# A change to a kernel

A Trainium2 kernel in raw Bass. Each change is traced through the code before it is run; then its result is given, and at the end why.

## The inputs

From the reference program:

~~~python
D_MODEL = 1024
BATCH = 1
SEQ = 256
DEPTH = 2
N_MIXERS = 2
N_HEADS = 16
HEAD_DIM = D_MODEL // N_HEADS
Q_BLOCK = 128
CONV_WIDTH = 3
D_FF = 4 * D_MODEL
PLE_DIM = 256
N_ATTN = (DEPTH + 1) // 2
N_CONV = DEPTH // 2
RMS_EPS = 1e-6
NEG_INF = -1e30
CHUNK = 64
N_A_LAYERS = DEPTH // 2
N_B_LAYERS = DEPTH - N_A_LAYERS
RWKV_HEAD = 64
RWKV_HEADS = D_MODEL // RWKV_HEAD
DECAY_LORA = 64
A_LORA = 64
GATE_LORA = 160
LNX_EPS = 64e-5
DA_HEAD_DIM = 64
DA_HEADS = D_MODEL // (2 * DA_HEAD_DIM)
DA_V_DIM = 2 * DA_HEAD_DIM
ROPE_DIM = DA_HEAD_DIM // 4
ROPE_THETA = 500000.0
SUBLN_EPS = 1e-5
D_FF_2 = ((8 * D_MODEL + 3 * 256 - 1) // (3 * 256)) * 256
NORM_EPS = 1e-6
_drawn_inputs = setup_inputs
def setup_inputs(seed=0):
    out = dict(first_inputs(seed))
    for name, value in second_inputs(seed + 1).items():
        if name != "x":
            out[name + "_2"] = value
    return out
def setup_inputs(seed=0):
    import zlib
    import numpy as np
    out = dict(_drawn_inputs(seed))
    spreads = {}
    factors = {'g_mix_2': 6.025,
     'g_ffn_2': 40.462,
     'rw_w1_2': 24.266,
     'rw_w2_2': 23.449,
     'rw_a0_2': 6.699,
     'rw_k_k_2': 123.078,
     'rw_k_a_2': 4.032,
     'rw_lnx_w_2': 200.0,
     'rw_lnx_b_2': 200.0,
     'kv_g_2': 200.0,
     'k_norm_g_2': 200.0,
     'da_q_norm_g_2': 200.0,
     'da_lam_q1_2': 4.24,
     'da_lam_k1_2': 3.249,
     'da_lam_q2_2': 46.01,
     'da_lam_k2_2': 8.0,
     'da_subln_g_2': 200.0,
     'rw_w0_2': 3.651}
    for name, (base, spread) in spreads.items():
        noise = np.random.default_rng([zlib.crc32(name.encode()), seed]).standard_normal(out[name].shape)
        drawn = base * np.exp(spread * noise) if base else spread * noise
        out[name] = __import__('jax').numpy.asarray(drawn.astype(out[name].dtype))
    for name, factor in factors.items():
        out[name] = (out[name] * factor).astype(out[name].dtype)
    return out
~~~

## The kernel

This version passes the check below. Parts that the changes do not touch are left out, as marked.

~~~python
import concourse.bass as bass
from concourse import mybir
import math
import numpy as np
F32 = mybir.dt.float32
F32R = mybir.dt.float32r
ALU = mybir.AluOpType
ACT = mybir.ActivationFunctionType
AX = mybir.AxisListType
D = 1024
S = 256
NH = 16
NCHUNK_LOG = 5
# ... lines 14 to 44 stand in the diff
    c[:, C_CM:C_CM + 128] = np.where(q > r, np.float32(NEG), 0)
    c[:, C_DM:C_DM + 128] = np.where((q // 64) > (r // 64), np.float32(NEG), 0)
    c[:, C_TRI:C_TRI + 128] = r <= q
    c[:, C_ONE:C_ONE + 128] = 1.0
    inv = np.power(np.float32(500000.0), -np.arange(0, 16, 2, dtype=np.float32) / np.float32(16))
    ang = np.arange(256, dtype=np.float32)[:, None] * inv[None, :].astype(np.float32)
    c[:, C_COS:C_COS + 16] = np.cos(ang).reshape(2, 128, 8).transpose(1, 0, 2).reshape(128, 16)
    c[:, C_SIN:C_SIN + 16] = np.sin(ang).reshape(2, 128, 8).transpose(1, 0, 2).reshape(128, 16)
    return c
class Eng:
    def __init__(self, sem):
        self.sem, self.n, self.ops, self.seen = sem, 0, [], {}
    def wait(self, *toks):
        for t in toks:
            if t is None:
                continue
            if isinstance(t, list):
                self.wait(*t)
                continue
            sem, val = t
            if self.seen.get(sem.name, 0) < val:
                self.seen[sem.name] = val
                self.ops.append(lambda e, sem=sem, val=val: e.wait_ge(sem, val))
    def go(self, fn, *toks):
        self.wait(*toks)
        self.ops.append(fn)
    def do(self, fn, *toks):
        self.wait(*toks)
        self.n += 1
        self.ops.append(lambda e: fn(e).then_inc(self.sem, 1))
        return (self.sem, self.n)
    def play(self, e):
        for f in self.ops:
# ... lines 78 to 86 stand in the diff
        @block.sync
        def _(e):
            sp.play(e)
        @block.gpsimd
        def _(e):
            po.play(e)
        @block.scalar
        def _(e):
            ac.play(e)
        @block.vector
        def _(e):
            ve.play(e)
# ... lines 99 to 105 stand in the diff
    def at(name, where, shape, dt=F32):
        return nc.alloc_sbuf_tensor_at(name, shape, dt, offset=where)
    def place(nbytes):
        o = off[0]
        off[0] += (nbytes + 31) // 32 * 32
        assert off[0] <= end, (off[0], end)
# ... lines 112 to 118 left out
    def sem(name):
        sem_n[0] += 1
        return nc.alloc_semaphore(name)
    PS = nc.alloc_psum_tensor("PS", [128, 4096], F32)
    def bank(b, lo=0, hi=512, p0=0, p1=128):
        return PS[p0:p1, b * 512 + lo:b * 512 + hi]
    pe, ve, ac, po, sp = (Eng(sem(f"s_{x}")) for x in ("pe", "ve", "ac", "po", "sp"))
    ctx["engines"] = (pe, ve, ac, po, sp)
# ... lines 127 to 130 left out
    CC = sb("CC", [128, C_N])
# ... lines 132 to 134 left out
    X = sb("X", [128, 2, D])
# ... lines 136 to 144 left out
    def small(lo, n=1):
        return SM[:, lo:lo + n]
    s_stage = [sem(f"s_st{i}") for i in range(NSTAGE)]
    s_par = [sem(f"s_pr{i}") for i in range(NPAR)]
    s_misc = [0]
    def dma_once(dst, src, *toks, eng=None):
        s_misc[0] += 1
        s = sem(f"s_m{s_misc[0]}")
        (eng or sp).go(lambda e: e.dma_start(dst, src).then_inc(s, 16), *toks)
        return (s, 16)
# ... lines 155 to 157 left out
    def u(src, cols=1024, p0=0, p1=128, gain=None):
# ... lines 159 to 197 left out
        for _ in range(FG[-1] // 128):
# ... lines 199 to 238 left out
    def prow(src, n=1024):
# ... lines 240 to 253 left out
    def par_load():
# ... lines 255 to 258 left out
        src, n = params[i]
        sp.go(lambda e: e.dma_start(PR[i % NPAR][:, 0:n], src.partition_broadcast(128)).then_inc(s_par[i % NPAR], 16),
# ... lines 261 to 272 left out
    def unit_load():
# ... lines 274 to 290 left out
        else:
            src = parts[0][3]
            dst = t[p0:p1, 0:cols]
            if len(src.shape) == 3:
                dst = dst.rearrange("p (k n) -> p k n", k=src.shape[1])
            sp.go(lambda e: e.dma_start(dst, src).then_inc(s, 16))
# ... lines 297 to 299 left out
    def unit_split():
# ... lines 301 to 307 left out
        _, p0, p1, cols = units[i]
# ... lines 309 to 337 left out
    def mm(o, l, r, start, stop, skip=True):
        pe.go(lambda e: e.matmul(o, l, r, start=start, stop=stop, skip_group_check=skip))
    def mm_t(o, l, r, start, stop, skip=True):
        return pe.do(lambda e: e.matmul(o, l, r, start=start, stop=stop, skip_group_check=skip))
# ... lines 342 to 347 left out
    def tr_t(o, i):
        return pe.do(lambda e: e.transpose(o, i, ID))
    def kind_a(xs, kbs, banks, first=True, last=True, xt=None, end=False):
# ... lines 351 to 355 left out
        if end:
            cut = sum(len(g) for g in groups) - 3
# ... lines 358 to 389 left out
    for _ in range(NPAR):
# ... lines 391 to 400 left out
    po.wait(t_cc, t_mh, t_mhw)
    bfree = {b: None for b in range(8)}
# ... lines 403 to 405 left out
    xtok = [t_x, t_x]
# ... lines 407 to 412 left out
    def transpose_split(src, stok, m, banks, xs, outf=None, *toks):
# ... lines 414 to 416 left out
        for n in range(2):
# ... lines 418 to 420 left out
            if outf is None:
                ps = bank(banks[n]).rearrange("p (b t) -> p b t", b=4)
# ... lines 423 to 427 left out
        if outf is not None:
            ps = PS[:, banks[0] * 512:banks[0] * 512 + 1024].rearrange("p (b t) -> p b t", b=8)
# ... lines 430 to 468 left out
        bfree[b] = r
# ... lines 470 to 476 left out
    def add_norm(p, banks, tok, src=None, pw=None):
        g, gt, gi = p
        for m in range(2):
            if src is None:
                o = [bank(banks[2 * m + n]) for n in range(2)]
            else:
                o = [src[:, m, n * 512:n * 512 + 512] for n in range(2)]
# ... lines 484 to 490 left out
            if src is None:
# ... lines 492 to 494 left out
            if pw is None:
                a = ve.do(lambda e, q=q, sqc=sqc: e.scalar_tensor_tensor(q, sqc[0], D * 1e-6, sqc[1], ALU.add, ALU.add), A1)
            else:
                s4 = S4[:, m:m + 1]
                a = ve.do(lambda e, q=q, sqc=sqc, s4=s4: e.scalar_tensor_tensor(q, sqc[0], sqc[1], s4, ALU.add, ALU.mult), A1, pw)
                a = ve.do(lambda e, q=q: e.tensor_scalar(q, q, D * 1e-6, None, ALU.add), a)
            a = po.do(lambda e, q=q: e.tensor_tensor(q, q, MH, ALU.pow), a)
# ... lines 502 to 508 left out
            for n in range(2):
                xx = X[:, m, n * 512:n * 512 + 512]
                d.append(ve.do(lambda e, xx=xx, xs=xs, q=q, n=n: e.scalar_tensor_tensor(xx, xs[n], q, xx, ALU.mult, ALU.add), a, V0, V1))
            xparts[m] = ([d[0]], [d[1]])
            xn_free[m] = d[1]
            xtok[m] = d[1]
# ... lines 515 to 520 stand in the diff
        E = [ar(f"E{diff}{i}", 6, [128, 384], F32, 1536 * i) for i in range(4)]
        PT = [ar(f"PT{diff}{i}", 7, [128, 384], F32, 1536 * i) for i in range(3)]
        PC = [ar(f"PC{diff}{i}", *((7, [128, 384], F32, 1536 * (3 + i)) if i < 2 else (6, [128, 384], F32, 6144))) for i in range(3)]
        NM = small(0, 32)
        RS = small(32, 32)
        RI = small(64, 32)
        NL = small(96, 32)
# ... lines 528 to 531 left out
        def scores(h):
# ... lines 533 to 537 left out
            for qb in range(2):
                n = 128 * (qb + 1)
                o = bank(b, 128 * qb, 128 * qb + n)
                mm(o, q[:, qb * 128:(qb + 1) * 128], k[:, 0:n], True, False)
                if aug is not None:
                    mm(o, aug[0][:, h, qb * 128:(qb + 1) * 128], aug[1][:, h, 0:n], False, False)
                st[h] = mm_t(bank(b, 128 * qb + n - 128, 128 * qb + n), IDR[:, :], MR[:, :], False, True)
        def softmax(h):
            b = h % 4
            a = ve.do(lambda e: e.tensor_reduce(NM[:, 2 * h:2 * h + 1], bank(b, 0, 128), AX.X, ALU.max, negate=True), st[h])
            a = ve.do(lambda e: e.tensor_reduce(NM[:, 2 * h + 1:2 * h + 2], bank(b, 128, 384), AX.X, ALU.max, negate=True))
            for qb in range(2):
                c0, c1 = 128 * qb, 128 * qb + 128 * (qb + 1)
                x = ac.do(lambda e, c0=c0, c1=c1, qb=qb: e.activation(
                    E[h % 4][:, c0:c1], bank(b, c0, c1), ACT.Exp, bias=NM[:, 2 * h + qb:2 * h + qb + 1],
# ... lines 553 to 556 left out
            if diff and h % 2:
                z = ve.do(lambda e: e.tensor_scalar(NL[:, 2 * h:2 * h + 2], RI[:, 2 * h:2 * h + 2], NLAM, None, ALU.mult), y)
                j = h // 2
                for qb in range(2):
                    c0, c1 = 128 * qb, 128 * qb + 128 * (qb + 1)
# ... lines 562 to 564 left out
                for qb in range(2):
                    c0, c1 = 128 * qb, 128 * qb + 128 * (qb + 1)
# ... lines 567 to 571 left out
        def flip(j):
            b = 4 + j % 2
            src = PC[j % 3] if diff else E[j % 4]
# ... lines 575 to 588 left out
        per = 4 if diff else 8
# ... lines 590 to 653 left out
    bfree[4] = a
# ... lines 655 to 660 left out
    po.wait(o1, o2)
# ... lines 662 to 667 left out
    def evac_b(dst, banks, tok, scale, *toks):
        a = ac.do(lambda e: e.activation(dst[:, 0:4, :], PS[:, banks[0] * 512:banks[0] * 512 + 1024].rearrange("p (b t) -> p b t", b=4),
                                         ACT.Copy, scale=scale), tok, *toks)
        b = ve.do(lambda e: e.tensor_scalar(dst[:, 4:8, :], PS[:, banks[2] * 512:banks[2] * 512 + 1024].rearrange("p (b t) -> p b t", b=4),
                                            scale, None, ALU.mult), tok, *toks)
# ... lines 673 to 677 left out
    def evac_a(dst, banks, tok, *toks, scaled=False):
        sc = small(500) if scaled else 1.0
        a = ac.do(lambda e: e.activation(dst[:, 0, :], PS[:, banks[0] * 512:banks[0] * 512 + 1024], ACT.Copy, scale=sc), tok[0], *toks)
        if scaled:
            b = ve.do(lambda e: e.tensor_scalar(dst[:, 1, :], PS[:, banks[2] * 512:banks[2] * 512 + 1024], small(501), None, ALU.mult), tok[1], *toks)
        else:
            b = ve.do(lambda e: e.tensor_copy(dst[:, 1, :], PS[:, banks[2] * 512:banks[2] * 512 + 1024]), tok[1], *toks)
        bfree[banks[0]] = bfree[banks[1]] = a
        bfree[banks[2]] = bfree[banks[3]] = b
# ... lines 687 to 700 left out
    last_pe = (pe.sem, pe.n)
    xt = [transpose_split(ON[:, m, :], ro[m], m, (2 * m, 2 * m + 1), XS[0], None, xfree[0]) for m in range(2)]
    q = xt[1]
    jk_free[0] = last_pe
    xn_free[0] = xn_free[1] = last_pe
    wait_banks([4, 5, 6, 7])
    xfree[1] = q
# ... lines 708 to 713 stand in the diff
    hx_free = [None, None]
    hr_free = [None]
    emb = []
    def mlp(layer, po_):
        xt, rt = raw_t(0)
# ... lines 719 to 722 left out
        lt = dma_once(PTT[:, :, :], A["pT"][layer].rearrange("(k p) t -> p k t", p=128), xtok)
# ... lines 724 to 728 left out
        def act(g, tok):
            xh, xl = HX[g % 2]
            ts = []
            for z in range(2):
                ps = PS[:, z * 1024:z * 1024 + 1024].rearrange("p (b t) -> p b t", b=4)
                bs = slice(4 * z, 4 * z + 4)
                a = ac.do(lambda e, ps=ps, bs=bs: e.activation(R[:, bs, :], ps, ACT.Relu), tok, hr_free[0])
                b = ve.do(lambda e, ps=ps, bs=bs: e.scalar_tensor_tensor(HU[:, bs, :], ps, 0.0, R[:, bs, :], ALU.max, ALU.mult), a)
                bfree[2 * z] = bfree[2 * z + 1] = b
                c = ac.do(lambda e, bs=bs: e.activation(xh[:, bs, :], HU[:, bs, :], ACT.Copy), b, hx_free[g % 2])
                d = po.do(lambda e, bs=bs: e.tensor_tensor(xl[:, bs, :], HU[:, bs, :], xh[:, bs, :].bitcast(F32), ALU.subtract), b, c, hx_free[g % 2])
# ... lines 740 to 759 left out
        emb.append(kind_a((PH, PL), range(2), (0, 1, 2, 3)))
        add_norm(po_, (4, 5, 6, 7), t, pw=pw)
        rt_free[0] = xtok[1]
    def ple(i, pp):
        SG, EE = ar(f"SG{i}", 6, [128, 2, D]), ar(f"EE{i}", 7, [128, 2, D])
# ... lines 765 to 770 left out
        for m in range(2):
            a = ac.do(lambda e, m=m: e.activation(SG[:, m, :], PS[:, 2048 + m * 1024:2048 + m * 1024 + 1024], ACT.Sigmoid, scale=small(500 + m)), tg[m], hr_free[0], rt)
            b = ve.do(lambda e, m=m: e.tensor_tensor(EE[:, m, :], PS[:, m * 1024:m * 1024 + 1024], SG[:, m, :], ALU.mult), a)
            bfree[4 + 2 * m] = bfree[5 + 2 * m] = a
            bfree[2 * m] = bfree[2 * m + 1] = b
            ts.append(b)
        rt_free[0] = a
        hr_free[0] = ts[1]
# ... lines 779 to 785 stand in the diff
    CG = ar("CG", 6, [128, 8, S])
    ZP = ar("ZP", 7, [128, 8, S])
    ZC = ar("ZC", 8, [128, 8, S])
    ZB = ar("ZB", 9, [128, 8, S])
    wait_banks([0, 1, 2, 3])
# ... lines 791 to 793 left out
    rt_free[0] = (ve.sem, ve.n)
    wait_banks([4, 5, 6, 7])
    t = kind_b(XS[0], range(8), (4, 5, 6, 7))
    zt = []
    for z in range(2):
        bs = slice(4 * z, 4 * z + 4)
        ps = PS[:, 2048 + z * 1024:2048 + z * 1024 + 1024].rearrange("p (b t) -> p b t", b=4)
        b = ve.do(lambda e, ps=ps, bs=bs: e.tensor_tensor(ZP[:, bs, :], ps, CG[:, bs, :], ALU.mult), t, a, hr_free[0])
        bfree[4 + 2 * z] = bfree[5 + 2 * z] = b
    sb8 = SBT[:, :].unsqueeze(1).to_broadcast([128, 8, S])
    for _ in range(2):
        b = ve.do(lambda e: e.tensor_tensor(ZP[:, :, :], ZP[:, :, :], sb8, ALU.mult), b, tsb)
    tz = b
    for j in range(8):
        w = [small(208 + 8 * k + j) for k in range(3)]
        c1 = ac.do(lambda e, j=j, w=w: e.activation(ZC[:, j, :], ZP[:, j, :], ACT.Copy, scale=w[2]), tz, t_cw, hx_free)
        c2 = ve.do(lambda e, j=j, w=w: e.scalar_tensor_tensor(ZC[:, j, 1:S], ZP[:, j, 0:S - 1], w[1], ZC[:, j, 1:S], ALU.mult, ALU.add), c1, t_cw)
        c3 = ve.do(lambda e, j=j, w=w: e.scalar_tensor_tensor(ZC[:, j, 2:S], ZP[:, j, 0:S - 2], w[0], ZC[:, j, 2:S], ALU.mult, ALU.add), c2)
    c3 = ve.do(lambda e: e.tensor_tensor(ZC[:, :, :], ZC[:, :, :], sb8, ALU.mult), c3)
# ... lines 813 to 817 left out
    for z in range(2):
        bs = slice(4 * z, 4 * z + 4)
        ps = PS[:, z * 1024:z * 1024 + 1024].rearrange("p (b t) -> p b t", b=4)
        b = ve.do(lambda e, ps=ps, bs=bs: e.tensor_tensor(ZB[:, bs, :], ps, ZC[:, bs, :], ALU.mult), t, c3, hx_free)
        bfree[2 * z] = bfree[2 * z + 1] = b
        c = ac.do(lambda e, bs=bs: e.activation(XS[1][0][:, bs, :], ZB[:, bs, :], ACT.Copy), b, xfree[1])
        dd = ve.do(lambda e, bs=bs: e.tensor_tensor(XS[1][1][:, bs, :], ZB[:, bs, :], XS[1][0][:, bs, :].bitcast(F32), ALU.subtract), c, xfree[1])
        q += [c, dd]
    hr_free[0] = dd
    hx_free[0] = hx_free[1] = dd
    pe.wait(q)
    wait_banks([4, 5, 6, 7])
# ... lines 830 to 837 stand in the diff
    HH = ar("HH", 7, [128, 8, S])
    XI = ar("XI", 8, [128, 8, S])
    z0 = ve.do(lambda e: e.memset(HT[:, :, 0:1], 0.0), hr_free[0], xend)
    def to_ht(m, ps, t):
        cs = slice(1 + m * 128, 1 + m * 128 + 128)
        if m == 0:
            return ac.do(lambda e: e.activation(HT[:, :, cs], ps, ACT.Copy), t, hr_free[0], xend)
        return ve.do(lambda e: e.tensor_copy(HT[:, :, cs], ps), t, hr_free[0], xend)
    th = norm_t(param(), 0, 0, to_ht)
    t_hh = [ve.do(lambda e, bs=bs: e.tensor_tensor(HH[:, bs, :], HT[:, bs, 0:S], HT[:, bs, 1:S + 1], ALU.subtract), th, z0, xend)
            for bs in (slice(0, 4), slice(4, 8))]
    xi_free = [xend, xend]
    XM = XS + [(ar("XH2", 9, [128, 8, S], F32R), ar("XL2", 10, [128, 8, S], F32R))]
    xfree.append(xend)
    def mix(i, xs_i, eng=ve):
        xh, xl = XM[xs_i]
        r = []
        for g in range(2):
            bs = slice(4 * g, 4 * g + 4)
            for j in range(4 * g, 4 * g + 4):
                t = ve.do(lambda e, j=j: e.scalar_tensor_tensor(XI[:, j, :], HH[:, j, :], small(256 + 8 * i + j), HT[:, j, 1:S + 1],
                                                                ALU.mult, ALU.add), t_hh[g], t_mu, xi_free[g])
            a = ac.do(lambda e, bs=bs: e.activation(xh[:, bs, :], XI[:, bs, :], ACT.Copy), t, xfree[xs_i])
            r.append((g, bs, a))
# ... lines 862 to 864 left out
    SG, AG, GG = ar("SGR", 9, [128, 2, D]), ar("AGR", 10, [128, 2, D]), ar("GGR", 11, [128, 2, D])
# ... lines 866 to 872 left out
    KN = ar("KN", 12, [128, 2, D])
    KK = ar("KK", 13, [128, 2, D])
# ... lines 875 to 878 left out
    m1 = mix(1, 1)
# ... lines 880 to 888 left out
    pe.wait(m1, xend)
# ... lines 890 to 899 left out
    bfree[4], bfree[5] = a, b
# ... lines 901 to 906 left out
    for kk in range(2):
        i, h, l = take()
        for k4 in range(4):
            k = 4 * kk + k4
            for o in range(2):
                c0 = k4 * 160 + 32 * o
# ... lines 913 to 926 left out
    for which in range(2):
# ... lines 928 to 930 left out
        tt = []
# ... lines 932 to 937 left out
        dst = (SG, AG)[which]
# ... lines 939 to 951 left out
    tt = [None, None]
    for z2, (src, kp, hl_) in enumerate((((GH, GL), (0, 128), (h, l)), ((GH2, GL2), (96, 128), (h2, l2)))):
# ... lines 954 to 997 left out
        bfree[b4] = t_pp
# ... lines 999 to 1002 left out
    RN = ar("RN", 5, [128, 2, D])
# ... lines 1004 to 1015 left out
        bfree[b4] = t_px
    wait_banks([0])
    pe.wait(t_pp)
    for p in range(8):
        for m in range(2):
            t = mm_t(bank(0, p * 4 + 2 * m, p * 4 + 2 * m + 2), PP[:, m, p * 128:p * 128 + 128], CC[:, 63:128:64], True, True)
    PE_ = small(384, 32)
    t_pe = ve.do(lambda e: e.tensor_copy(PE_, bank(0, 0, 32)), t)
    bfree[0] = t_pe
    rkp, rkt, rki = param()
    BO = small(352, 32)
# ... lines 1027 to 1029 left out
    tb_ = ve.do(lambda e: e.tensor_tensor(AG[:, :, :], AG[:, :, :], PI[:, :, :], ALU.mult), t_b, t_pi)
    kind_a(XM[0], range(3, 4), (4, 5, 6, 7), first=False, last=False)
    tk_ = ve.do(lambda e: e.tensor_tensor(KN[:, :, :], KN[:, :, :], PI[:, :, :], ALU.mult), t_pi, a)
    kind_a(XM[0], range(4, 5), (4, 5, 6, 7), first=False, last=False)
    tr_ = ve.do(lambda e: e.tensor_tensor(RN[:, :, :], RN[:, :, :], PP[:, :, :], ALU.mult), t_pp, a)
    ta_ = ve.do(lambda e: e.scalar_tensor_tensor(KK[:, :, :], KK[:, :, :], -1.0, PX[:, :, :], ALU.mult, ALU.mult), t_px, t_b)
# ... lines 1036 to 1040 left out
    t_bo = ve.do(lambda e: e.tensor_reduce(BO, hd(TT), AX.X, ALU.add), a)
    VN = ar("VN", 6, [128, 2, D])
    ev = evac_a(VN, (4, 5, 6, 7), tvv, m3)
    nat_ready = [tb_, tk_, tr_, ta_, t_bo]
    Ra, Aa, Ba, Ka = RN, KK, AG, KN
    allp = [t for t in (tvv[1], trr[1], t)]
    free_slots = {0: [0, 1, 2, 3], 1: [4, 7, 8, 9]}
    class Set:
        pass
    sets = []
    for s in range(2):
        Z_ = Set()
        Z_.s = s
        sl = free_slots[s]
        def cut(name, j, extra, shape):
            return ar(f"{name}_{s}", sl[j], shape, F32, extra)
# ... lines 1057 to 1064 stand in the diff
        Z_.WZ = cut("WZ", 3, 0, [128, 4, 128])
        Z_.QT = cut("QT", 3, 2048, [128, 256])
# ... lines 1067 to 1187 stand in the diff
            for c in range(4):
                m, cc = c // 2, c % 2
                q = 2 * m + hl
                h = 2 * p + hl
# ... lines 1192 to 1198 stand in the diff
                q = 2 * m + hl
                h = 2 * p + hl
# ... lines 1201 to 1225 stand in the diff
        while gens:
            for g in list(gens):
                try:
                    next(g)
                except StopIteration:
                    gens.remove(g)
# ... lines 1232 to 1234 left out
    def finish(d, toks):
        def cols(x):
            return x[:, :, 256 * d:256 * d + 256].rearrange("p m (h v) -> p m h v", v=64)
        def row(x):
            return x[:, 256 * d:256 * d + 256].unsqueeze(1).to_broadcast([128, 2, 256])
        def st(base):
            return small(base, 32).rearrange("p (m h) -> p m h", m=2)[:, :, 4 * d:4 * d + 4]
        def b64(x):
            return x.unsqueeze(3).to_broadcast([128, 2, 4, 64])
        y, y2 = cols(Ra), Ra[:, :, 256 * d:256 * d + 256]
        yq = KK[:, :, 256 * d:256 * d + 256]
        mu, vr, bo = st(416), st(448), st(352)
        bv = po.do(lambda e: e.tensor_tensor(cols(VN), cols(VN), b64(bo), ALU.mult), toks, t_bo)
        a = ve.do(lambda e: e.tensor_reduce(mu, y, AX.X, ALU.add), toks)
        yield
        a = ve.do(lambda e: e.tensor_scalar(mu, mu, 1.0 / 64, None, ALU.mult), a)
        yield
        a = ve.do(lambda e: e.tensor_tensor(y, y, b64(mu), ALU.subtract), a)
        yield
        b = ac.do(lambda e: e.activation(yq, y2, ACT.Square), a)
        c = ve.do(lambda e: e.tensor_reduce(vr, cols(KK), AX.X, ALU.add), b)
        yield
        c = ve.do(lambda e: e.tensor_scalar(vr, vr, 1.0 / 64, 64e-5, ALU.mult, ALU.add), c)
        mh = MHW[:, 0:8].rearrange("p (m h) -> p m h", m=2)
        c = po.do(lambda e: e.tensor_tensor(vr, vr, mh, ALU.pow), c)
        yield
        c = ve.do(lambda e: e.tensor_tensor(y, y, b64(vr), ALU.mult), c)
        yield
        c = ve.do(lambda e: e.tensor_tensor(y2, y2, row(lw), ALU.mult), c, lwt)
        yield
        c = ve.do(lambda e: e.tensor_tensor(y2, y2, row(lb), ALU.add), c, lbt)
        yield
# ... lines 1267 to 1278 stand in the diff
    jk_free[0] = scan_done
    wait_banks([4, 5, 6, 7])
    t = kind_a(XS[0], range(8), (4, 5, 6, 7), xt=res, end=True)
    xfree[0] = xfree[1] = t[1]
    def add_plain(banks, tok, scaled=False):
        for m in range(2):
            d_ = []
            for n in range(2):
                x_, o_ = X[:, m, n * 512:n * 512 + 512], bank(banks[2 * m + n])
                if scaled:
                    d_.append(ve.do(lambda e, x_=x_, o_=o_, m=m: e.scalar_tensor_tensor(x_, o_, small(500 + m), x_, ALU.mult, ALU.add), tok[m]))
                else:
                    d_.append(ve.do(lambda e, x_=x_, o_=o_: e.tensor_tensor(x_, x_, o_, ALU.add), tok[m]))
                bfree[banks[2 * m + n]] = d_[n]
# ... lines 1293 to 1298 stand in the diff
        xt, rt = raw_t(0)
        tsb = row_scale(rt, 4)
        pe.wait(xt)
        hx = {}
        R = HR[0]
        def act(g, tok):
            nb = FG[g] // 128
            xh, xl = HX[g % 2]
            gp = PS[:, 0:nb * 256].rearrange("p (b t) -> p b t", b=nb)
            up = PS[:, nb * 256:2 * nb * 256].rearrange("p (b t) -> p b t", b=nb)
            sb = SBT[:, :].unsqueeze(1).to_broadcast([128, nb, S])
# ... lines 1310 to 1315 left out
            c = ac.do(lambda e: e.activation(xh[:, 0:nb, :], HU[:, 0:nb, :], ACT.Copy), b, hx_free[g % 2])
# ... lines 1317 to 1330 left out
                xfree[0] = t
            act(g, t)
            if g:
                down(g - 1)
        t = down(len(FG) - 1)
# ... lines 1336 to 1341 stand in the diff
    tl = []
    for n, nm in enumerate(("da_lam_q1_2", "da_lam_k1_2", "da_lam_q2_2", "da_lam_k2_2")):
        tl.append(dma_once(LQ[:, n, :], A[nm][0].partition_broadcast(128), fdone))
    QG = ar("QG", 8, [128, 3, 128], F32, 1024)
    tl.append(dma_once(QG[:, 0, 0:64], A["k_norm_g_2"].partition_broadcast(128), fdone))
    tl.append(dma_once(QG[:, 1, 0:64], A["da_q_norm_g_2"][0].partition_broadcast(128), fdone))
    tl.append(dma_once(QG[:, 2, :], A["da_subln_g_2"][0].partition_broadcast(128), fdone))
    NLAM = LM[:, 4:5]
    ve.wait(tl)
    for j in range(2):
        a = ve.do(lambda e, j=j: e.tensor_tensor(LQ[:, 2 * j, :], LQ[:, 2 * j, :], LQ[:, 2 * j + 1, :], ALU.mult), t_cw)
        a = ve.do(lambda e, j=j: e.tensor_reduce(LM[:, j:j + 1], LQ[:, 2 * j, :], AX.X, ALU.add), a)
# ... lines 1354 to 1364 left out
    def qk_rope(tok, banks, gi, scale, DT):
        e1 = evac_a(QK, banks, tok, qk_free[0], scaled=True)
        NQ = small(464 - 208, 32)
        b = [ac.do(lambda e, m=m: e.activation(QS[:, m, :], QK[:, m, :], ACT.Square), e1, qk_free[0]) for m in range(2)]
        c = ve.do(lambda e: e.tensor_reduce(NQ, hd(QS), AX.X, ALU.add), b)
        c = rstd(NQ, NQ, 64, 1e-6, c)
        d_ = ve.do(lambda e: e.tensor_tensor(hd(QK), hd(QK), bc32(NQ), ALU.mult), c)
        g = QG[:, gi, 0:64].unsqueeze(1).to_broadcast([128, 32, 64])
# ... lines 1373 to 1375 left out
        cos = CC[:, C_COS:C_COS + 16].rearrange("p (m j) -> p m j", m=2).unsqueeze(2).to_broadcast([128, 2, 16, 8])
        sin = CC[:, C_SIN:C_SIN + 16].rearrange("p (m j) -> p m j", m=2).unsqueeze(2).to_broadcast([128, 2, 16, 8])
# ... lines 1378 to 1385 left out
        for m in range(2):
            def to(m, ps, t):
                cs = slice(m * 128, m * 128 + 128)
                return ac.do(lambda e: e.activation(DT[:, :, cs], ps, ACT.Copy, scale=scale), t, fdone)
            rr.append(transpose_split(QK[:, m, :], t0, m, (banks[2 * m], banks[2 * m] + 1), None, to))
# ... lines 1391 to 1410 left out
    NO = small(144, 16)
    hv = lambda x: x[:, :, :].rearrange("p m (h d) -> p (m h) d", d=128)
    b = [ac.do(lambda e, m=m: e.activation(QS2[:, m, :], ON2[:, m, :], ACT.Square), ro[m], xn_free, jk_free[0]) for m in range(2)]
    c = ve.do(lambda e: e.tensor_reduce(NO, hv(QS2), AX.X, ALU.add), b)
    c = rstd(NO, NO, 128, 1e-5, c)
    c = ve.do(lambda e: e.tensor_tensor(hv(ON2), hv(ON2), NO.unsqueeze(2).to_broadcast([128, 16, 128]), ALU.mult), c)
    c = ve.do(lambda e: e.tensor_tensor(hv(ON2), hv(ON2), QG[:, 2, :].unsqueeze(1).to_broadcast([128, 16, 128]), ALU.mult), c)
    xt = [transpose_split(ON2[:, m, :], c, m, (2 * m, 2 * m + 1), XS[0], None, xfree[0]) for m in range(2)]
    q = xt[1]
    jk_free[0] = c
    wait_banks([4, 5, 6, 7])
    t = kind_a(XS[0], range(8), (4, 5, 6, 7), xt=xt, end=True)
# ... lines 1423 to 1428 stand in the diff
    assert n_used[0] == len(units), (n_used, len(units))
def host_arrays(inputs):
    arrays = {}
    for name, v in inputs.items():
        if name == "p":
            arrays["pT"] = np.ascontiguousarray(np.asarray(v)[:, 0].transpose(0, 2, 1))
        elif name == "conv_w":
            arrays["conv_wT"] = np.ascontiguousarray(np.asarray(v)[0].reshape(24, 128).T)
        elif name == "rw_mu_2":
            arrays["rw_muT"] = np.ascontiguousarray(np.asarray(v)[0].reshape(48, 128).T)
        else:
            arrays[name] = np.ascontiguousarray(v)
    arrays["consts"] = constant_array()
    ng = np.asarray(inputs["norm_g"])
    gs = [ng[i, j] for i in range(2) for j in (0, 2, 4)]
    gs += [np.asarray(inputs["g_ffn_2"])[0], np.asarray(inputs["kv_g_2"]), np.asarray(inputs["g_mix_2"])[1], np.asarray(inputs["g_ffn_2"])[1]]
    arrays["gains"] = np.ascontiguousarray(np.concatenate([g.reshape(8, 128).T for g in gs], axis=1))
    return arrays
def kernel(**inputs):
# ... lines 1448 to 1451 left out
    A = {n: nc.dram_tensor("in_" + n, a.shape, mybir.dt.from_np(a.dtype), kind="ExternalInput").ap() for n, a in arrays.items()}
    out = nc.dram_tensor("out_x", (1, S, D), F32, kind="ExternalOutput").ap()
    program(nc, A, out)
    r = run_bass_kernel_spmd(nc, [{"in_" + n: a for n, a in arrays.items()}], core_ids=[0])
    return r.results[0]["out_x"]
~~~

## The check

Each version is built for the chip and then run in the instruction-level simulator with its race detector on. The run must end, and the outputs must be finite and agree with the reference within bounds. A version can fail by a data race, a semaphore race, a deadlock, NaN or inf, wrong values, a read of memory that it has not written, or a refusal by the build. The simulator fills memory that was never written with NaN and refuses most reads of bytes that still belong to an earlier tile. The race detector takes semaphore waits and drains, with what follows from them, as order. Queue order serves between TensorE's matmuls and transposes, except in the row-tile case below; on another engine it does not order a compute instruction's write after an earlier compute instruction's read, whatever the distance. It also counts as data races, when nothing orders them, two engines on one PSUM bank and 32-partition quadrant, reads included; two matmuls from different row tiles of one tiling mode into one bank and quadrant; and two Pool instructions in which different Q7 cores both read or both write the same 16 partitions, the cores being counted from each operand's start partition. A wait on an engine's compute instruction covers its earlier compute instructions. Most reads of SBUF or PSUM bytes last written under another tensor's name are refused, padding included.

## Change 1, to the kernel above

~~~diff
--- before.py
+++ after.py
@@ -14,31 +14,33 @@
 NEG = -1.0e30
 EM05 = 0.6065306597126334
 LAM_INIT = 0.8 - 0.6 * math.exp(-0.3)
-C_ID2 = 0
-C_M1 = 256
-C_LV = 512
-C_SUI = 1152
-C_BD = 1408
-C_CM = 1536
-C_DM = 1664
-C_TRI = 1792
-C_ONE = 1920
-C_COS = 2048
-C_SIN = 2064
-C_N = 2080
+C_ID = 0
+C_IDC = 128
+C_M1C = 192
+C_M1T = 256
+C_LV = 384
+C_SUI = 704
+C_BD = 960
+C_CM = 1088
+C_DM = 1216
+C_TRI = 1344
+C_ONE = 1472
+C_COS = 1600
+C_SIN = 1616
+C_N = 1632
 def constant_array():
     c = np.zeros((128, C_N), np.float32)
     i = np.arange(128)
     r, q = i[:, None], i[None, :]
     same = (r // 64) == (q // 64)
-    c[:, C_ID2:C_ID2 + 128] = c[:, C_ID2 + 128:C_ID2 + 256] = np.eye(128)
-    m1 = (r % 2 == 1) & (q == r - 1)
-    c[:, C_M1:C_M1 + 128] = m1
-    c[:, C_M1 + 128:C_M1 + 256] = m1.T
+    c[:, C_ID:C_ID + 128] = np.eye(128)
+    rc, qc = r % 64, np.arange(64)[None, :]
+    c[:, C_IDC:C_IDC + 64] = rc == qc
+    c[:, C_M1C:C_M1C + 64] = (rc % 2 == 1) & (qc == rc - 1)
+    c[:, C_M1T:C_M1T + 128] = (q % 2 == 1) & (r == q - 1)
     for n in range(5):
         m = 2 << n
-        lv = ((r // m) % 2 == 1) & ((q // m) == (r // m) - 1)
-        c[:, C_LV + 128 * n:C_LV + 128 * (n + 1)] = lv
+        c[:, C_LV + 64 * n:C_LV + 64 * (n + 1)] = ((rc // m) % 2 == 1) & ((qc // m) == (rc // m) - 1)
     c[:, C_SUI:C_SUI + 128] = same & (r < q)
     c[:, C_SUI + 128:C_SUI + 256] = same & (r <= q)
     c[:, C_BD:C_BD + 128] = same
@@ -78,9 +80,14 @@
             f(e)
 NSPLIT, NSTAGE, NPAR = 5, 5, 3
 LOOK = NSPLIT - 1
-def program(nc, A, out):
+class Stop(Exception):
+    pass
+def program(nc, A, out, stop=None, dbg=None):
     ctx = {}
-    emit(nc, A, out, ctx)
+    try:
+        emit(nc, A, out, ctx, stop, dbg)
+    except Stop:
+        pass
     pe, ve, ac, po, sp = ctx["engines"]
     sp.wait(*ctx["finals"])
     with nc.Block() as block:
@@ -99,7 +106,7 @@
         @block.tensor
         def _(e):
             pe.play(e)
-def emit(nc, A, out, ctx):
+def emit(nc, A, out, ctx, stop=None, dbg=None):
     off = [nc.sbuf_base() if callable(nc.sbuf_base) else nc.sbuf_base]
     off[0] = (off[0] + 63) // 64 * 64
     end = nc.sbuf_usable_end() if callable(nc.sbuf_usable_end) else nc.sbuf_usable_end
@@ -515,6 +522,11 @@
         par_done(gi, V0)
     def wait_banks(bs):
         pe.wait(*[bfree[b] for b in bs])
+    def debug(name, aps, toks):
+        for dst, src in aps:
+            t = dma_once(dst, src, *toks)
+            finals.append(t)
+        raise Stop
     finals = []
     ctx["finals"] = finals
     def attention(QT, KT, V, tq, tk, tv, diff, aug, ON, vfree):
@@ -708,6 +720,8 @@
     t = kind_a(XS[0], range(8), (4, 5, 6, 7), xt=xt, end=True)
     xfree[0] = t[1]
     add_norm(param(), (4, 5, 6, 7), t)
+    if stop == "attn":
+        debug("x", [(dbg, X[:, :, :])], xtok)
     HR = [ar(f"HR{i}", 6 + i, [128, 8, S]) for i in range(2)]
     HU = ar("HU", 8, [128, 8, S])
     HX = [(ar(f"HXH{i}", 9 + 2 * i, [128, 8, S], F32R), ar(f"HXL{i}", 10 + 2 * i, [128, 8, S], F32R)) for i in range(2)]
@@ -779,7 +793,11 @@
         add_norm(pp, None, ts, EE)
         hr_free[0] = xtok[1]
     mlp(0, param())
+    if stop == "mlp":
+        debug("x", [(dbg, X[:, :, :])], xtok)
     ple(0, param())
+    if stop == "ple":
+        debug("x", [(dbg, X[:, :, :])], xtok)
     t_cw = dma_once(small(208, 24), A["conv_wT"], d)
     xt, rt = raw_t(0)
     pe.wait(xt)
@@ -830,8 +848,12 @@
     t = kind_a(XS[1], range(8), (4, 5, 6, 7), end=True)
     xfree[1] = t[1]
     add_norm(param(), (4, 5, 6, 7), t)
+    if stop == "conv":
+        debug("x", [(dbg, X[:, :, :])], xtok)
     mlp(1, param())
     ple(1, param())
+    if stop == "ple1":
+        debug("x", [(dbg, X[:, :, :])], xtok)
     xend = xtok[1]
     t_mu = dma_once(small(256, 48), A["rw_muT"], c3)
     HT = ar("HT", 6, [128, 8, S + 1])
@@ -1057,8 +1079,10 @@
         Z_.T4 = cut("T4", 0, 0, [128, 2, 4, 128])
         Z_.LG = cut("LG", 0, 4096, [128, 4, 256])
         Z_.MG = cut("MG", 1, 0, [128, 4, 256])
-        Z_.XX = cut("XX", 1, 4096, [128, 4, 256])
-        Z_.Z = cut("Z", 2, 0, [128, 4, 128])
+        Z_.XE = cut("XE", 1, 4096, [128, 4, 128])
+        Z_.XC = cut("XC", 1, 6144, [128, 4, 64])
+        Z_.ZC = cut("ZC", 1, 7168, [128, 4, 64])
+        Z_.ZE = cut("ZE", 2, 0, [128, 4, 128])
         Z_.KB = cut("KB", 2, 2048, [128, 2, 2, 128])
         Z_.MV = cut("MV", 2, 4096, [128, 4, 64])
         Z_.BB = cut("BB", 2, 5120, [128, 2, 2, 128])
@@ -1067,121 +1091,137 @@
         Z_.TC = cut("TC", 3, 3072, [128, 4, 64])
         Z_.TB = cut("TB", 3, 4096, [128, 4, 128])
         Z_.ET = cut("ET", 3, 6144, [128, 4, 128])
-        Z_.free = [nat_ready, allp]
+        Z_.head_free = [nat_ready, allp]
+        Z_.tail_free = [nat_ready, allp]
+        Z_.zero = [po.do(lambda e, Z_=Z_: e.memset(Z_.ET[:, :, :], 0.0), nat_ready, allp),
+                   po.do(lambda e, Z_=Z_: e.memset(Z_.ZE[:, :, :], 0.0))]
         Z_.bk = [4 * s + k for k in range(4)]
         sets.append(Z_)
     sui2 = CC[:, C_SUI:C_SUI + 256].unsqueeze(1).to_broadcast([128, 2, 256])
     y_tok = []
-    def pair(p, z):
-        b0, b1, b2, b3 = z.bk
-        fr = z.free
+    def q4(x):
+        return x.rearrange("p (q t) -> p q t", q=4)
+    def head(p, z):
+        _, b1, b2, _ = z.bk
+        fr = z.head_free
         pc = slice(p * 128, p * 128 + 128)
-        wait_banks([b0, b1])
+        wait_banks([b1, b2])
         pe.wait(nat_ready)
+        flat = z.T4[:, :, :, :].rearrange("p m x t -> p m (x t)")
+        tt = []
         for m in range(2):
             for x, src in enumerate((Aa, Ra, Ba, Ka)):
-                t = tr_t(bank(z.bk[m], x * 128, x * 128 + 128), src[:, m, pc])
-        flat = z.T4[:, :, :, :].rearrange("p m x t -> p m (x t)")
-        a = ac.do(lambda e: e.activation(flat[:, 0, :], bank(b0), ACT.Copy), t, fr)
-        b = ac.do(lambda e: e.activation(flat[:, 1, :], bank(b1), ACT.Copy))
-        bfree[b0], bfree[b1] = a, b
+                t = tr_t(bank(z.bk[1 + m], x * 128, x * 128 + 128), src[:, m, pc])
+            bfree[z.bk[1 + m]] = ac.do(lambda e, m=m: e.activation(flat[:, m, :], bank(z.bk[1 + m]), ACT.Copy), t, fr)
+            tt.append(bfree[z.bk[1 + m]])
         bd = CC[:, C_BD:C_BD + 128].rearrange("p (c k) -> p c k", c=2).unsqueeze(1).to_broadcast([128, 2, 2, 64])
-        bbs = []
+        z.bbs = []
         for m in range(2):
             for dst, src in ((z.BB, Ba), (z.KB, Ka)):
                 s_ = src[:, m, pc].rearrange("p (h k) -> p h k", h=2).unsqueeze(2).to_broadcast([128, 2, 2, 64])
                 o_ = dst[:, m, :, :].rearrange("p h (c k) -> p h c k", c=2)
-                bbs.append(po.do(lambda e, s_=s_, o_=o_: e.tensor_tensor(o_, s_, bd, ALU.mult), nat_ready, fr))
-        ze = po.do(lambda e: e.memset(z.ET[:, :, :], 0.0), fr)
+                z.bbs.append(po.do(lambda e, s_=s_, o_=o_: e.tensor_tensor(o_, s_, bd, ALU.mult), nat_ready, fr))
         yield
-        pe.wait(a, b)
+        pe.wait(tt)
         T4 = z.T4
+        for x, dst in ((2, z.LG), (3, z.MG)):
+            wait_banks([b1, b2])
+            for hl in range(2):
+                r = slice(64 * hl, 64 * hl + 64)
+                b = z.bk[1 + hl]
+                for m in range(2):
+                    t = mm_t(bank(b, m * 256, m * 256 + 256), T4[r, m, x, :], flat[r, m, 0:256], True, True)
+                c = ve.do(lambda e, hl=hl, b=b, dst=dst: e.tensor_tensor(dst[:, hl::2, :], bank(b).rearrange("p (m t) -> p m t", m=2), sui2, ALU.mult), t, fr)
+                bfree[b] = c
+            if x == 2:
+                z.lg = c
+            else:
+                z.mg = c
+            yield
+        wait_banks([b1, b2])
+        for m in range(2):
+            for hl in range(2):
+                r = slice(64 * hl, 64 * hl + 64)
+                q = 2 * m + hl
+                for cc in range(2):
+                    ck = slice(64 * cc, 64 * cc + 64)
+                    t = mm_t(bank(z.bk[1 + hl], m * 64, m * 64 + 64, 64 * cc, 64 * cc + 64), T4[r, m, 0, ck], T4[r, m, 2, ck], True, True)
+        def bc(col, n):
+            return CC[:, col:col + n].unsqueeze(1).to_broadcast([128, 4, n])
         for hl in range(2):
-            r = slice(64 * hl, 64 * hl + 64)
-            for m in range(2):
-                t = mm_t(bank(z.bk[hl], m * 256, m * 256 + 256), T4[r, m, 2, :], flat[r, m, 0:256], True, True)
-            c = ve.do(lambda e, hl=hl: e.tensor_tensor(z.LG[:, hl::2, :], bank(z.bk[hl]).rearrange("p (m t) -> p m t", m=2), sui2, ALU.mult), t, fr)
-            bfree[z.bk[hl]] = c
-        lg = c
-        wait_banks([b2, b3])
-        for hl in range(2):
-            r = slice(64 * hl, 64 * hl + 64)
-            for m in range(2):
-                t = mm_t(bank(z.bk[2 + hl], m * 256, m * 256 + 256), T4[r, m, 3, :], flat[r, m, 0:256], True, True)
-            c = ve.do(lambda e, hl=hl: e.tensor_tensor(z.MG[:, hl::2, :], bank(z.bk[2 + hl]).rearrange("p (m t) -> p m t", m=2), sui2, ALU.mult), t, fr)
-            bfree[z.bk[2 + hl]] = c
-        mg = c
-        yield
-        wait_banks([b0, b1])
-        m1b = CC[:, C_M1:C_M1 + 128].unsqueeze(1).to_broadcast([128, 2, 128])
-        for hl in range(2):
-            r = slice(64 * hl, 64 * hl + 64)
-            for m in range(2):
-                t = mm_t(bank(z.bk[hl], m * 128, m * 128 + 128), T4[r, m, 0, :], T4[r, m, 2, :], True, True)
-            c = ve.do(lambda e, hl=hl: e.tensor_tensor(z.XX[:, hl::2, 0:128], bank(z.bk[hl], 0, 256).rearrange("p (m t) -> p m t", m=2), m1b, ALU.mult), t, fr)
-            bfree[z.bk[hl]] = c
-        m1t = CC[:, C_M1 + 128:C_M1 + 256].unsqueeze(1).to_broadcast([128, 4, 128])
-        c2 = ve.do(lambda e: e.tensor_tensor(z.XX[:, :, 128:256], z.LG[:, :, 0:128], m1t, ALU.mult), lg, fr)
-        id4 = CC[:, C_ID2:C_ID2 + 256].unsqueeze(1).to_broadcast([128, 4, 256])
-        xx = ve.do(lambda e: e.tensor_tensor(z.XX[:, :, :], z.XX[:, :, :], id4, ALU.add), c, c2)
-        wait_banks([b3])
-        pe.wait(mg, ev)
+            c = ve.do(lambda e, hl=hl: e.tensor_tensor(z.XC[:, hl::2, :], bank(z.bk[1 + hl], 0, 128).rearrange("p (m t) -> p m t", m=2),
+                                                       CC[:, C_M1C:C_M1C + 64].unsqueeze(1).to_broadcast([128, 2, 64]), ALU.mult), t, fr)
+            bfree[z.bk[1 + hl]] = c
+        z.xc = ve.do(lambda e: e.tensor_tensor(z.XC[:, :, :], z.XC[:, :, :], bc(C_IDC, 64), ALU.add), c)
+        c = ve.do(lambda e: e.tensor_tensor(z.XE[:, :, :], z.LG[:, :, 0:128], bc(C_M1T, 128), ALU.mult), z.lg, fr)
+        z.xe = ve.do(lambda e: e.tensor_tensor(z.XE[:, :, :], z.XE[:, :, :], bc(C_ID, 128), ALU.add), c)
+        wait_banks([b2])
+        pe.wait(z.mg, ev)
         for m in range(2):
             for hl in range(2):
                 q = 2 * m + hl
                 h = 2 * p + hl
-                t = mm_t(bank(b3, q * 64, q * 64 + 64), z.MG[:, q, 0:128], VN[:, m, h * 64:h * 64 + 64], True, True)
-        mv = ac.do(lambda e: e.activation(z.MV[:, :, :], bank(b3, 0, 256).rearrange("p (q v) -> p q v", q=4), ACT.Copy), t, fr)
-        bfree[b3] = mv
+                t = mm_t(bank(b2, q * 64, q * 64 + 64), z.MG[:, q, 0:128], VN[:, m, h * 64:h * 64 + 64], True, True)
+        z.mv = ac.do(lambda e: e.activation(z.MV[:, :, :], q4(bank(b2, 0, 256)), ACT.Copy), t, fr)
+        bfree[b2] = z.mv
         yield
+    def solve(p, z):
+        b0, b1, b2, b3 = z.bk
+        xc, xe = z.xc, z.xe
+        ze_free = z.zero
         for n in range(5):
             wait_banks([b0])
-            pe.wait(xx, lg)
+            pe.wait(xc, z.lg)
             for q in range(4):
-                t = mm_t(bank(b0, q * 128, q * 128 + 128), z.LG[:, q, 0:128], z.XX[:, q, 0:128], True, True)
-            lv = CC[:, C_LV + 128 * n:C_LV + 128 * n + 128].unsqueeze(1).to_broadcast([128, 4, 128])
-            zt = ve.do(lambda e, lv=lv: e.tensor_tensor(z.Z[:, :, :], bank(b0).rearrange("p (q t) -> p q t", q=4), lv, ALU.mult), t, fr)
-            bfree[b0] = zt
+                t = mm_t(bank(b0, q * 64, q * 64 + 64), z.LG[:, q, 0:128], z.XC[:, q, :], True, True)
+            lv = CC[:, C_LV + 64 * n:C_LV + 64 * n + 64].unsqueeze(1).to_broadcast([128, 4, 64])
+            zc = ve.do(lambda e, lv=lv: e.tensor_tensor(z.ZC[:, :, :], q4(bank(b0, 0, 256)), lv, ALU.mult), t)
+            bfree[b0] = zc
+            zx = [ac.do(lambda e, r=r: e.activation(z.ZE[r:r + 64, :, r:r + 64], z.ZC[r:r + 64, :, :], ACT.Copy), zc, ze_free) for r in (0, 64)]
             yield
-            wait_banks([b1, b2])
-            pe.wait(zt)
+            if n < 4:
+                wait_banks([b2])
+                pe.wait(zc, xe)
+                for q in range(4):
+                    t = mm_t(bank(b2, q * 64, q * 64 + 64), z.XE[:, q, :], z.ZC[:, q, :], True, True)
+                xc = ve.do(lambda e: e.tensor_tensor(z.XC[:, :, :], z.XC[:, :, :], q4(bank(b2, 0, 256)), ALU.add), t)
+                bfree[b2] = xc
+            wait_banks([b1])
+            pe.wait(zx, xe)
             for q in range(4):
-                o = lambda a, b: bank(z.bk[1 + q // 2], (q % 2) * 256 + a, (q % 2) * 256 + b)
-                if n < 4:
-                    mm(o(0, 128), z.XX[:, q, 128:256], z.Z[:, q, :], True, True)
-                t = mm_t(o(128, 256), z.Z[:, q, :], z.XX[:, q, 128:256], True, True)
-            c0 = 0 if n < 4 else 128
-            src = PS[:, b1 * 512:b1 * 512 + 1024].rearrange("p (q t) -> p q t", q=4)[:, :, c0:256]
-            xx = ve.do(lambda e, src=src, c0=c0: e.tensor_tensor(z.XX[:, :, c0:256], z.XX[:, :, c0:256], src, ALU.add), t)
-            bfree[b1] = bfree[b2] = xx
+                t = mm_t(bank(b1, q * 128, q * 128 + 128), z.ZE[:, q, :], z.XE[:, q, :], True, True)
+            ze_free = t
+            xe = ve.do(lambda e: e.tensor_tensor(z.XE[:, :, :], z.XE[:, :, :], q4(bank(b1)), ALU.add), t)
+            bfree[b1] = xe
             yield
         wait_banks([b0])
-        pe.wait(xx, mv)
+        pe.wait(xe, z.mv)
         for m in range(2):
             for hl in range(2):
                 q = 2 * m + hl
                 h = 2 * p + hl
-                mm(bank(b0, q * 128, q * 128 + 64), z.XX[:, q, 128:256], Aa[:, m, h * 64:h * 64 + 64], True, True)
-                t = mm_t(bank(b0, q * 128 + 64, q * 128 + 128), z.XX[:, q, 128:256], z.MV[:, q, :], True, True)
-        wz = ac.do(lambda e: e.activation(z.WZ[:, :, :], bank(b0).rearrange("p (q t) -> p q t", q=4), ACT.Copy), t, fr)
+                mm(bank(b0, q * 128, q * 128 + 64), z.XE[:, q, :], Aa[:, m, h * 64:h * 64 + 64], True, True)
+                t = mm_t(bank(b0, q * 128 + 64, q * 128 + 128), z.XE[:, q, :], z.MV[:, q, :], True, True)
+        wz = ac.do(lambda e: e.activation(z.WZ[:, :, :], q4(bank(b0)), ACT.Copy), t, z.head_free)
         bfree[b0] = wz
         yield
         wait_banks([b1, b2])
-        pe.wait(wz, bbs)
+        pe.wait(wz, z.bbs)
         for hl in range(2):
             for m in range(2):
                 q = 2 * m + hl
                 t1_ = mm_t(bank(b1, m * 128, m * 128 + 128, 64 * hl, 64 * hl + 64), z.WZ[:, q, 0:64], z.LG[:, q, 128:256], True, True)
                 t2_ = mm_t(bank(b2, m * 128, m * 128 + 128, 64 * hl, 64 * hl + 64), z.WZ[:, q, 0:64], z.BB[:, m, hl, :], True, True)
         qt = ve.do(lambda e: e.tensor_tensor(z.QT[:, :].rearrange("p (m t) -> p m t", m=2), bank(b1, 0, 256).rearrange("p (m t) -> p m t", m=2),
-                                             z.T4[:, :, 1, :], ALU.add), t1_, fr)
+                                             z.T4[:, :, 1, :], ALU.add), t1_, z.tail_free)
         bfree[b1] = qt
         ets = []
         for hl in range(2):
             r0 = 64 * hl
             idh = CC[r0:r0 + 64, r0:r0 + 64].unsqueeze(1).to_broadcast([64, 4, 64])
             ets.append(ve.do(lambda e, r0=r0, idh=idh: e.tensor_tensor(
-                z.ET[r0:r0 + 64, :, r0:r0 + 64], bank(b2, 0, 256, r0, r0 + 64).rearrange("p (c k) -> p c k", c=4), idh, ALU.add), t2_, ze, fr))
+                z.ET[r0:r0 + 64, :, r0:r0 + 64], bank(b2, 0, 256, r0, r0 + 64).rearrange("p (c k) -> p c k", c=4), idh, ALU.add),
+                t2_, z.zero, z.tail_free))
         bfree[b2] = ets
         wait_banks([b0])
         for hl in range(2):
@@ -1192,7 +1232,7 @@
                 o = bank(b0, c * 64, c * 64 + 64, 64 * hl, 64 * hl + 64)
                 mm(o, z.BB[:, m, hl, cc * 64:cc * 64 + 64], z.WZ[:, q, 64:128], c == 0, False)
                 t = mm_t(o, z.KB[:, m, hl, cc * 64:cc * 64 + 64], VN[:, m, h * 64:h * 64 + 64], False, c == 0)
-        tf = t
+        z.tf = t
         wait_banks([b3])
         for m in range(2):
             for hl in range(2):
@@ -1201,25 +1241,31 @@
                 o = bank(b3, q * 64, q * 64 + 64)
                 mm(o, z.LG[:, q, 128:256], z.WZ[:, q, 64:128], q == 0, False)
                 t = mm_t(o, z.MG[:, q, 128:256], VN[:, m, h * 64:h * 64 + 64], False, False)
+        z.qt, z.ets = qt, ets
+        z.head_free = [t, qt, ets]
         yield
+    def tail(p, z):
+        b0, _, _, b3 = z.bk
+        pc = slice(p * 128, p * 128 + 128)
+        tf, fr = z.tf, z.tail_free
         for c in range(3):
             if c:
-                pe.wait(ets, tc_)
+                pe.wait(z.ets, tc_)
                 tf = mm_t(bank(b0, c * 64, c * 64 + 64), z.ET[:, c, :], z.TC[:, c - 1, :], False, True)
-            tc_ = ve.do(lambda e, c=c: e.tensor_scalar(z.TC[:, c, :], bank(b0, c * 64, c * 64 + 64), small(384 + 4 * p + c), None, ALU.mult), tf, t_pe, fr)
+            tc_ = ve.do(lambda e, c=c, tf=tf: e.tensor_scalar(z.TC[:, c, :], bank(b0, c * 64, c * 64 + 64), small(384 + 4 * p + c), None, ALU.mult), tf, t_pe, fr)
             bd2 = CC[:, C_BD:C_BD + 128].rearrange("p (h v) -> p h v", h=2)
             tb2 = ve.do(lambda e, c=c: e.tensor_tensor(z.TB[:, c, :].rearrange("p (h v) -> p h v", h=2),
                                                        z.TC[:, c, :].unsqueeze(1).to_broadcast([128, 2, 64]), bd2, ALU.mult), tc_, fr)
-            pe.wait(tb2, qt)
+            yield
+            pe.wait(tb2, z.qt)
             c1 = c + 1
             m, cc = c1 // 2, c1 % 2
             t = mm_t(bank(b3, m * 128, m * 128 + 128, 64 * cc, 64 * cc + 64), z.QT[:, m * 128 + cc * 64:m * 128 + cc * 64 + 64],
                      z.TB[:, c, :], False, True)
-            yield
         bfree[b0] = tc_
         y = ac.do(lambda e: e.activation(Ra[:, :, pc], bank(b3, 0, 256).rearrange("p (m t) -> p m t", m=2), ACT.Copy), t)
         bfree[b3] = y
-        z.free = [y, t, (ve.sem, ve.n), (po.sem, po.n)]
+        z.tail_free = t
         y_tok.append(y)
     def run(gens):
         gens = list(gens)
@@ -1267,12 +1313,17 @@
         c = ve.do(lambda e: e.tensor_tensor(y2, y2, VN[:, :, 256 * d:256 * d + 256], ALU.add), c, bv)
         yield
         y_res[d // 2].append(ve.do(lambda e: e.tensor_tensor(y2, y2, GG[:, :, 256 * d:256 * d + 256], ALU.mult), c, tgg))
+    run([head(0, sets[0]), head(1, sets[1])])
     for d in range(4):
-        run([pair(2 * d, sets[0]), pair(2 * d + 1, sets[1])] + ([finish(d - 1, y_tok[2 * d - 2:2 * d])] if d else []))
+        ps = [(2 * d + s_, sets[s_]) for s_ in range(2)]
+        run([solve(*x) for x in ps] + ([finish(d - 1, y_tok[2 * d - 2:2 * d])] if d else []))
+        run([tail(*x) for x in ps] + ([head(p + 2, z) for p, z in ps] if d < 3 else []))
     run([finish(3, y_tok[6:8])])
     par_done(lwi, y_res)
     par_done(lbi, y_res)
-    scan_done = [sets[0].free, sets[1].free]
+    scan_done = [sets[0].head_free, sets[1].head_free, sets[0].tail_free, sets[1].tail_free, y_tok]
+    if stop == "scan":
+        debug("x", [(dbg, Ra[:, :, :])], y_tok)
     res = [transpose_split(Ra[:, m, :], ([y_res[0]], [y_res[1]]), m, (2 * m, 2 * m + 1), XS[0], None, scan_done) for m in range(2)]
     q = res[1]
     xn_free[0] = xn_free[1] = q
@@ -1293,6 +1344,8 @@
             xparts[m] = ([d_[0]], [d_[1]])
             xtok[m] = d_[1]
     add_plain((4, 5, 6, 7), t)
+    if stop == "rwkv":
+        debug("x", [(dbg, X[:, :, :])], xtok)
     hr_free[0] = [scan_done, t[1], q, y_res]
     hx_free[0] = hx_free[1] = hr_free[0]
     def ffn():
@@ -1336,6 +1389,8 @@
         add_plain((4, 5, 6, 7), t, scaled=True)
         rt_free[0] = xtok[1]
     ffn()
+    if stop == "ffn":
+        debug("x", [(dbg, X[:, :, :])], xtok)
     fdone = [hx_free, hr_free[0]]
     LQ = ar("LQ", 8, [128, 4, 64])
     LM = small(232, 8)
@@ -1423,6 +1478,8 @@
     xfree[0] = t[1]
     add_plain((4, 5, 6, 7), t)
     hr_free[0] = hx_free[0] = hx_free[1] = [t[1], q]
+    if stop == "da":
+        debug("x", [(dbg, X[:, :, :])], xtok)
     ffn()
     for m in range(2):
         finals.append(dma_once(out[0, m * 128:(m + 1) * 128, :], X[:, m, :], xtok[m]))
~~~

### Trace

1. Hunks in order.
- Constants: C_ID2, C_M1 and C_LV become C_ID, C_IDC, C_M1C, C_M1T and a 64-wide C_LV; C_N goes from 2080 to 1632.
- `Stop`, `stop`, `dbg`, `debug`: stubs at attn, mlp, ple, conv, ple1, scan, rwkv, ffn and da.
- Set buffers: XX and Z become XE, XC, ZC and ZE.
- `Z_.free` becomes `head_free` and `tail_free`; ET and ZE are zeroed once by Pool.
- `pair` becomes `head` (banks b1, b2), `solve` (b0 to b3) and `tail` (b0, b3), with a new schedule.
- `scan_done` is rebuilt from new tokens.

2. Constant offsets. 0, +128=128, +64=192, +64=256, +128=384, +5*64=704, +256=960, 1088, 1216, 1344, 1472, 1600, 1616, 1632. All agree. The literal reads `CC[:, 63:128:64]` and `CC[r0:r0+64, r0:r0+64]` need an identity in columns 0 to 127, and C_ID=0 supplies it. The definition of `ID` is in left-out lines, so a use of an old name there cannot be judged. CC shrinks, so space is no question.

3. Stubs. `kernel` calls `program(nc, A, out)`, so `stop` is None and every `if stop ==` is false. No semaphore or DMA is added.

4. Buffer overlap, in bytes per partition. Slot 1: MG 0-4096, XE 4096-6144, XC 6144-7168, ZC 7168-8192. Slot 2: ZE 0-2048, KB from 2048. Nothing overlaps, and ZC ends where XX ended.

5. Is the compact algebra right? LG[:, q, 0:128] is masked by `same & (r < q)`, so its transpose L is block diagonal by 64. L times the stacked XC gives [L0X0; L1X1], a 64-column result. The level mask in rc, qc equals the old one, because m = 2..32 divides 64 and r//m odd keeps r//m-1 in the same chunk. XE holds X transposed, so `XE` as lhsT with ZC gives XZ, compact. `ZE` as lhsT with XE gives Z^T X^T, which needs ZE fully block diagonal. M1C is (rc odd, qc = rc-1), M1T its transpose (q odd, r = q-1). The values match the old recurrence.

6. First XC product. `bank(z.bk[1 + hl], m * 64, m * 64 + 64, 64 * cc, 64 * cc + 64)` with K rows `r` of hl. Do two row tiles meet in one bank? hl=0 always goes to b1, hl=1 always to b2; cc changes only the column tile. Each bank sees one row tile. Output M=64 starts at partition 0 or 64. The view `XC[:, hl::2, :]` gives q = 2m+hl, as the columns m*64 do. Every matmul has start and stop true and nothing accumulates, so bit clearing between them is harmless.

7. ZE's off-diagonal blocks: who writes them? `z.zero` memsets both ET and ZE after `nat_ready, allp`, the same tokens that guarded KB and BB in that slot. ScalarE then writes only `[r:r+64, :, r:r+64]` and waits `ze_free = z.zero` at n=0; PE waits `zx`. PE therefore reads zeros plus fresh blocks. The diagonal-only writes of ET likewise leave its zeros standing across all four pairs of a set.

8. Solve, n=0. PE waits xc and lg and writes b0 columns 0-256. VectorE writes ZC after t. ScalarE copies to ZE after zc. PE waits zc, xe and writes b2; VectorE adds into XC after that t, which is later than PE's read of XC. PE waits zx and writes b1, all 512 columns; VectorE adds into XE after t, so both PE reads of XE are past.
n=2: ZC is overwritten. Has ScalarE finished reading the n=1 copy? zc waits the b0 matmul t, PE had already waited zx of n=1 before its ZE matmul, and t follows it in queue order. The chain closes, and ZE has `ze_free = t` besides.
n=4: the XC update is skipped; XE is still updated, and the WZ matmul waits `xe`.
Next pair, n=0: ze_free is again only z.zero. ZE's old reader is PE at n=4 of pair p-2; zx waits zc, which waits a later PE t. Ordered.

9. Does head(p+2) overwrite anything tail(p) reads? Head writes T4, LG, MG, BB, KB, XC, XE, MV. Tail reads ET, TC, TB, QT and the attributes z.tf, z.qt, z.ets; head sets lg, mg, xc, xe, mv, bbs. These are disjoint. Banks b1, b2 against b0, b3 are disjoint too.

10. Is `head_free = [t, qt, ets]` enough? Its t is the last b3 matmul, which covers PE reads of T4, LG, MG, BB, KB, MV and WZ. VectorE's read of T4 is qt. VectorE reads of LG and its XE updates precede qt on that engine. A same-engine write after read needs a wait, and `fr` carries qt and ets on VectorE's own semaphore. Pool's BB writes wait fr. The new list suffices without `(ve.sem, ve.n)`.

11. `tail_free = t`. PE waited tb2 for c=2 before this t, and tb2 waited tc_, so VectorE's TC and TB accesses are covered. ET reads at c=1 and 2 and QT reads precede t. Inside solve, qt and ets wait `z.tail_free`, which is still the previous tail's.

12. Tail banks. c=0: tc_ reads b0 after z.tf. c=1: `pe.wait(z.ets, tc_)` precedes the next b0 write, so PE and VectorE never share the bank. b3 is touched by PE alone until y. At c=2, `bfree[b0] = tc_` is the last reader. On b0 and b3 the start flags stay on c==0 and q==0, and tail adds to columns already written.

13. Schedule, d=1. finish(0) runs beside solve(2), solve(3). It writes Ra, KK and VN columns 0-255; the solves read Aa and VN in columns 256-511. y_tok[0:2] holds both tails of d=0, and each y waits t after all PE reads of those columns. During d=0, heads 2 and 3 read Ra columns 256-511 while tails write 0-255. d=3 starts no head; y_tok[6:8] exists for finish(3).

14. `scan_done`. The dropped ve and po tokens: Pool's BB and memset work reached PE through `z.bbs` and z.zero; tail's VectorE writes reached PE through tb2; finish's Pool and ScalarE work reaches `y_res`, which hr_free includes. Nested lists are unrolled by `wait`. XS[0] rewrites are ordered.

15. Deadlock and closures. Every token is of an already emitted instruction, so no cycle can form. Loop variables used by delayed lambdas (hl, b, dst, m, r, lv, r0, idh, c) are bound as defaults. Each new VectorE instruction has at most one PSUM tensor input; Pool touches only SBUF.

16. Weighing. No place followed to a fault. The riskiest new access is ScalarE's write of ZE and its read of the reused ZC; it closes by `pe.wait(zx, xe)` with zc's wait on the following b0 matmul. The remaining risk lies in left-out lines that might use the old constant names. A pass is expected.

Verdict before the run: it passes the check (chance of passing: 90 in 100).

### Result

The version passed the check.

## Why change 1 passed

A near version failed with a data race:

~~~text
PsumBankConflict: PSUM bank conflict (core 0): PE WRITE(PS) and the earlier PE WRITE(PS) both use PSUM bank 1, partitions 0-31, and nothing orders them: the earlier instruction is PE instruction #4654 and engine PE is only synchronized with PE instructions through #4649. PSUM collision: two Tensor Engine matmuls from different row tiles (stationary operands at SBUF partitions 0 and 64, tiling mode 64x64) write the same PSUM bank quadrant (partitions 0-63 and 0-63) without ordering. The PE array runs different row tiles of one tiling mode concurrently; on trn2 this is NRT error 1004 (PSUM_COLLISION) at 4 or more fp32 columns per matmul and silently wrong sums at 1-2 columns.
[cut]
~~~

From that version to this one:

~~~diff
--- before.py
+++ after.py
@@ -1146,12 +1146,15 @@
                 for cc in range(2):
                     ck = slice(64 * cc, 64 * cc + 64)
-                    t = mm_t(bank(b1, q * 64, q * 64 + 64, 64 * cc, 64 * cc + 64), T4[r, m, 0, ck], T4[r, m, 2, ck], True, True)
+                    t = mm_t(bank(z.bk[1 + hl], m * 64, m * 64 + 64, 64 * cc, 64 * cc + 64), T4[r, m, 0, ck], T4[r, m, 2, ck], True, True)
         def bc(col, n):
             return CC[:, col:col + n].unsqueeze(1).to_broadcast([128, 4, n])
-        c = ve.do(lambda e: e.tensor_tensor(z.XC[:, :, :], q4(bank(b1, 0, 256)), bc(C_M1C, 64), ALU.mult), t, fr)
-        bfree[b1] = c
+        for hl in range(2):
+            c = ve.do(lambda e, hl=hl: e.tensor_tensor(z.XC[:, hl::2, :], bank(z.bk[1 + hl], 0, 128).rearrange("p (m t) -> p m t", m=2),
+                                                       CC[:, C_M1C:C_M1C + 64].unsqueeze(1).to_broadcast([128, 2, 64]), ALU.mult), t, fr)
+            bfree[z.bk[1 + hl]] = c
         z.xc = ve.do(lambda e: e.tensor_tensor(z.XC[:, :, :], z.XC[:, :, :], bc(C_IDC, 64), ALU.add), c)
         c = ve.do(lambda e: e.tensor_tensor(z.XE[:, :, :], z.LG[:, :, 0:128], bc(C_M1T, 128), ALU.mult), z.lg, fr)
         z.xe = ve.do(lambda e: e.tensor_tensor(z.XE[:, :, :], z.XE[:, :, :], bc(C_ID, 128), ALU.add), c)
+        wait_banks([b2])
         pe.wait(z.mg, ev)
         for m in range(2):
~~~

The place most likely to break is the first XC product in `head`. Its operands `T4[r, m, 0, ck]` and `T4[r, m, 2, ck]` start at partition 0 for hl=0 and 64 for hl=1, so they use two row tiles. The output's partition range depends only on cc, so both hl values write the same quadrants.

The near version put all four q into `bank(b1, q * 64, ...)`. Its message names that pair: stationary operands at partitions 0 and 64, both writing bank 1 (b1 of set 0), partitions 0-63. Disjoint columns do not help. The PSUM page and the message state the rule: different row tiles of one tiling mode must not write one bank and quadrant unordered, and PE queue order is not enough.

The passing line, `bank(z.bk[1 + hl], m * 64, ...)`, sends hl=0 to b1 and hl=1 to b2. Each bank gets one row tile, and cc selects only the column tile. The evacuation follows with `XC[:, hl::2, :]`, and `bfree[z.bk[1 + hl]] = c` covers both banks. VectorE now reads b2 as well, so the added `wait_banks([b2])` holds the MV matmuls until that read ends. The LG and MG products split banks by hl in the same way.

On a chip. No chip run of this version is shown, and a pass in the simulator leaves that open.

The trace in hindsight. Step 6 decided it: one row tile per bank.

Step 7, "`z.zero` memsets both ET and ZE", holds for both sets: the ET lambda and the ZE lambda each bind `Z_=Z_`, so each call keeps its own set when it is played after the loop. Step 15's list of bound variables omits `Z_`, `s_` and `o_`, but the printed lambdas bind them as well.

Step 2 rested on left-out lines for `ID`; the pass settles that name. The pass also supports the token and schedule closures of steps 8 to 14, in the simulator.

To carry over. When small-K matmuls are repacked into fewer PSUM banks, list each one's stationary start partition against its bank and output quadrants, and keep unordered row tiles of one tiling mode in separate banks or quadrants.
